# A change to a kernel

A Trainium2 kernel in raw Bass for eight cores. Each change is traced through the code before it is run; then its result is given, and at the end why.

## The inputs

From the reference program:

~~~python
D_MODEL = 1024
BATCH = 16
SEQ = 4096
DEPTH = 1
PLE_DIM = 256
CHUNK = 128
A_WIDTH = 1024
A_GROUPS = 8
A_GROUP_DIM = A_WIDTH // A_GROUPS
B_WIDTH = 1024
B_CONV = 31
FFN_DIM = 2816
FFN_CONV = 3
IN_COLS = 2 * A_WIDTH + 2 * B_WIDTH + 2 * D_MODEL
EPS_RMS = 1e-6
EPS_LN = 1e-5
kernel_name = "hybrid_gmlp_conformer_gated_block"
def setup_inputs(seed: int = 0) -> dict:
    key = jax.random.key(seed)
    ks = jax.random.split(key, 32)
    f32 = jnp.float32
    def nrm(k, shape, scale):
        return jax.random.normal(k, shape, f32) * scale
    def gain(k, shape):
        return 1.0 + 0.01 * jax.random.normal(k, shape, f32)
    L = DEPTH
    return {
        "x": jax.random.normal(ks[0], (BATCH, SEQ, D_MODEL), f32),
        "p": jax.random.normal(ks[1], (DEPTH, BATCH, SEQ, PLE_DIM), f32),
        "g_mix": gain(ks[2], (L, D_MODEL)),
        "w_in": nrm(ks[3], (L, D_MODEL, IN_COLS), D_MODEL ** -0.5),
        "ln_v_g": gain(ks[4], (L, A_WIDTH)),
        "ln_v_b": nrm(ks[5], (L, A_WIDTH), 0.01),
        "w_s": nrm(ks[6], (L, A_GROUPS, CHUNK, CHUNK), CHUNK ** -0.5),
        "b_s": 1.0 + 0.1 * jax.random.normal(ks[7], (L, A_GROUPS, CHUNK), f32),
        "w_a_out": nrm(ks[8], (L, A_WIDTH, D_MODEL), A_WIDTH ** -0.5),
        "conv_b_w": nrm(ks[9], (L, B_CONV, B_WIDTH), B_CONV ** -0.5),
        "conv_b_b": nrm(ks[10], (L, B_WIDTH), 0.01),
        "ln_b_g": gain(ks[11], (L, B_WIDTH)),
        "ln_b_b": nrm(ks[12], (L, B_WIDTH), 0.01),
        "w_b_out": nrm(ks[13], (L, B_WIDTH, D_MODEL), B_WIDTH ** -0.5),
        "w_o": nrm(ks[14], (L, D_MODEL, D_MODEL), D_MODEL ** -0.5),
        "g_ffn": gain(ks[15], (L, D_MODEL)),
        "w_up": nrm(ks[16], (L, D_MODEL, 2 * FFN_DIM), D_MODEL ** -0.5),
        "ffn_conv_w": nrm(ks[17], (L, FFN_CONV, 2 * FFN_DIM), FFN_CONV ** -0.5),
        "ffn_conv_b": nrm(ks[18], (L, 2 * FFN_DIM), 0.01),
        "w_down": nrm(ks[19], (L, FFN_DIM, D_MODEL), FFN_DIM ** -0.5),
        "g_pg": gain(ks[20], (L, D_MODEL)),
        "w_pg": nrm(ks[21], (L, D_MODEL, D_MODEL), D_MODEL ** -0.5),
        "w_ple": nrm(ks[22], (L, PLE_DIM, D_MODEL), PLE_DIM ** -0.5),
        "g_ple": gain(ks[23], (L, D_MODEL)),
        "g_final": gain(ks[24], (D_MODEL,)),
    }
~~~

## The kernel

This version passes the check below. Parts that the changes do not touch are left out, as marked.

~~~python
import numpy as np
import concourse.bass as bass
import concourse.mybir as mybir
from concourse.bass_utils import run_bass_kernel_spmd
F32 = mybir.dt.float32
BF16 = mybir.dt.bfloat16
U8 = mybir.dt.uint8
AF = mybir.ActivationFunctionType
ALU = mybir.AluOpType
D = 1024
FF = 2816
NFC = 22
T = 512
EPS_RMS = 1e-6
EPS_LN = 1e-5
SAME_ENGINE_SYNC = True
OPT_TINY = True
OPT_CAST = True
OPT_SQ = False
# ... lines 20 to 32 stand in the diff
        n = int(np.prod(shape))
        self.nbytes = n * esz
        ap = arena[0:parts, off:off + n * esz].bitcast(dt)
        if len(shape) == 2:
            ap = ap.rearrange("p (a b) -> p a b", a=shape[0])
        elif len(shape) == 3:
            ap = ap.rearrange("p (a b c) -> p a b c", a=shape[0], b=shape[1])
# ... lines 40 to 43 left out
    def r(self, i=None, n=1):
        if i is None:
            return (self.off, self.nbytes)
        return (self.off + i * self.slot_bytes, n * self.slot_bytes)
# ... lines 48 to 55 left out
        assert w is v or (type(v) in (int, float, str, bool) and w == v) or repr(w) == repr(v), ("late-bound closure variable changed", fn.__code__.co_firstlineno)
class Prog:
# ... lines 58 to 61 left out
        self.lastw = {}
        self.readers = {}
        self.dcnt = {}
        self.small_base = small_base
        self.pe_names = []
    def cells(self, rng):
        if isinstance(rng, tuple) and isinstance(rng[0], str):
            return [rng]
        off, n = rng
        g = 32 if off >= self.small_base else 256
        return [("sb", g, c) for c in range(off // g, (off + n - 1) // g + 1)]
    def _deps(self, eng, reads, writes):
        need = {}
        def add(ev):
            if ev is None:
                return
            sem, val, src = ev
            if src == eng and (eng == "pe" or not SAME_ENGINE_SYNC):
                return
            if need.get(sem, 0) < val:
# ... lines 82 to 91 left out
        wd = self.waited[eng]
        for sem, val in need.items():
            if wd.get(sem, 0) < val:
                wd[sem] = val
                out.append((sem, val))
# ... lines 97 to 105 left out
    def op(self, eng, fns, reads, writes, fresh=False, tag=None):
        if not isinstance(fns, (list, tuple)):
            fns = [fns]
        if fresh:
            for w in writes:
                for c in self.cells(w):
                    assert c not in self.lastw or self.readers.get(c), ("overwriting unread data", c)
        waits = self._deps(eng, reads, writes)
        self.cnt[eng] += 1
        ev = (eng, self.cnt[eng], eng)
        self.ops[eng].append((waits, [_snap(f) for f in fns], (eng, 1), tag))
        self._commit(ev, reads, writes)
    def dma(self, sem, fn, reads, writes, eng="sp"):
        waits = self._deps(eng, reads, writes)
        self.dcnt[sem] = self.dcnt.get(sem, 0) + 16
        ev = (sem, self.dcnt[sem], "dma")
        self.ops[eng].append((waits, [_snap(fn)], (sem, 16), None))
        self._commit(ev, reads, writes)
        return ev
    def wait_all(self, eng, evs):
        waits = []
        wd = self.waited[eng]
        for sem, val, _ in evs:
            if wd.get(sem, 0) < val:
                wd[sem] = val
                waits.append((sem, val))
        self.ops[eng].append((waits, [], None, None))
def build_nc(n_seq, tps):
# ... lines 134 to 136 left out
    x_d = nc.dram_tensor("x", [ntok, D], F32, kind="ExternalInput").ap()
    p_d = nc.dram_tensor("p", [ntok, 256], F32, kind="ExternalInput").ap()
    w_in_d = nc.dram_tensor("w_in", [D, 6144], F32, kind="ExternalInput").ap()
    w_a_d = nc.dram_tensor("w_a_out", [D, D], F32, kind="ExternalInput").ap()
    w_b_d = nc.dram_tensor("w_b_out", [D, D], F32, kind="ExternalInput").ap()
    w_o_d = nc.dram_tensor("w_o", [D, D], F32, kind="ExternalInput").ap()
    w_up_d = nc.dram_tensor("w_up", [D, 2 * FF], F32, kind="ExternalInput").ap()
    w_dn_d = nc.dram_tensor("w_down", [FF, D], F32, kind="ExternalInput").ap()
# ... lines 145 to 155 stand in the diff
    arena = nc.alloc_sbuf_tensor("arena", [128, total], U8)
    cur = [0]
    def alloc(nbytes):
        o = cur[0]
        cur[0] += (nbytes + 511) // 512 * 512
        return o
    def buf(shape, dt, off=None):
        esz = 4 if dt == F32 else 2
        n = int(np.prod(shape)) * esz
        if off is None:
            off = alloc(n)
        return Buf(arena, off, shape, dt, esz)
    XBS = [buf([4, 1024], F32) for _ in range(2)]
    HT = buf([8, 512], BF16)
    WS = [buf([4096], BF16) for _ in range(NSLOT)]
    a1 = alloc(24576)
    GUT = buf([8, 512], BF16, a1)
# ... lines 173 to 190 stand in the diff
    OUTB = buf([4, 1024], F32, a2)
    HBT = [buf([1024], BF16) for _ in range(2)]
    JUNK = buf([1024], BF16)
    JUNKF = buf([1024], F32)
    PIN = buf([4, 256], F32)
    PBF = buf([4, 256], BF16)
    PT = buf([2, 512], BF16)
    GPLEB = buf([1024], F32)
    GFINB = buf([1024], F32)
    WST = buf([8, 128], BF16)
# ... lines 201 to 207 stand in the diff
    def sbuf_small(shape, dt=F32):
        esz = 4 if dt == F32 else 2
        n = int(np.prod(shape)) * esz
        o = cur[0]
        cur[0] += (n + 31) // 32 * 32
        return Buf(arena, o, shape, dt, esz)
    CV = sbuf_small([NCV])
    MHALF = sbuf_small([8])
    EPSB = sbuf_small([1])
    NSC = {k: [[sbuf_small([1]) for _ in range(3)] for _ in range(4)] for k in ("n1a", "n1b", "n2", "n3", "fin")}
# ... lines 218 to 223 stand in the diff
    SSP = sbuf_small([8])
    SP4 = sbuf_small([4])
    assert cur[0] <= total, (cur[0], total)
    ps = nc.alloc_psum_tensor("ps", [128, 4096], F32)
    def bank(b):
        return ps[:, b * 512:(b + 1) * 512]
    def bank_bf(b):
        return ps[:, b * 512:(b + 1) * 512].bitcast(BF16)
    P = Prog(small_base)
# ... lines 233 to 239 stand in the diff
    def wsrc(w_ap, c0, ncol):
        v = w_ap.rearrange("(kc p) n -> p kc n", p=128)
        return lambda kc0, nkc, _v=v, _c0=c0, _n=ncol: _v[:, kc0:kc0 + nkc, _c0:_c0 + _n]
    blocks = []
    def add_simple(w_ap, c0, gbase=None, nk=8, k0=0):
        src = wsrc(w_ap, c0, 512)
        pieces = []
        kc = 0
        while kc < nk:
            n = min(2, nk - kc)
            pieces.append((kc, n, 0, 512, (lambda a, b, _s=src, _k0=k0: _s(a + _k0, b))))
            kc += n
# ... lines 252 to 257 stand in the diff
    for i in range(2):
        add_simple(w_in_d, 5120 + 512 * i, CV_GMIX)
        add_simple(w_b_d, 512 * i)
    for i in range(2):
        add_simple(w_o_d, 512 * i)
    sple = w_ple_d.rearrange("(kc p) n -> p kc n", p=128)
    blocks.append(dict(nk=2, ncol=1024, gbase=None,
                       pieces=[(kc, 1, 0, 1024, (lambda a, b, _s=sple: _s[:, a:a + b, :])) for kc in range(2)]))
    for i in range(11):
        sg = wsrc(w_up_d, 256 * i, 256)
        sv = wsrc(w_up_d, FF + 256 * i, 256)
        pieces = []
        for kc in range(0, 8, 4):
            pieces.append((kc, 4, 0, 256, sg))
            pieces.append((kc, 4, 256, 256, sv))
        blocks.append(dict(nk=8, ncol=512, pieces=pieces, gbase=CV_GFFN))
    for tsg in range(2):
        for half in range(2):
            for (k0, nk) in ((0, 8), (8, 8), (16, 6)):
                add_simple(w_dn_d, 512 * half, None, nk=nk, k0=k0)
                if tsg == 1:
                    blocks[-1]["scr"] = len(blocks) - 1 - 6
    for i in range(2):
# ... lines 281 to 287 stand in the diff
    def slot_view(s, blk):
        nk, ncol = blk["nk"], blk["ncol"]
        return WS[s].ap[:, 0:nk * ncol].rearrange("p (k n) -> p k n", k=nk)
# ... lines 291 to 297 stand in the diff
        seen = set()
        for (kc0, nkc, col0, ncl, src) in blk["pieces"]:
            if (col0, ncl) in seen:
                continue
            seen.add((col0, ncl))
            sap = src(0, nk) if blk["nk"] != 2 or ncol != 1024 else src(0, 2)
            P.dma("cvb%d" % b, (lambda e, _o=dstv[:, :, col0:col0 + ncl], _i=sap: e.dma_start(out=_o, in_=_i)),
                  reads=[], writes=[], eng="pool")
        P.lastw[("dr", b)] = ("cvb%d" % b, P.dcnt["cvb%d" % b], "dma")
        P.readers[("dr", b)] = []
    def pump_convert(upto):
        while conv_issued[0] < min(upto, NBLK):
            record_convert(conv_issued[0])
            conv_issued[0] += 1
    def record_load(n):
        tile_i, b = divmod(n, NBLK)
        s = n % NSLOT
        blk = blocks[b]
        nel = blk["nk"] * blk["ncol"]
# ... lines 317 to 322 stand in the diff
    def pump():
        while wstate["issued"] < nblk_total and wstate["issued"] <= wstate["released"] + NSLOT:
            record_load(wstate["issued"])
            wstate["issued"] += 1
    wnext = [0]
    def get_block():
        n = wnext[0]
        wnext[0] += 1
        pump()
        assert wstate["issued"] > n, "weight block not loadable (slot not released)"
        blk = blocks[n % NBLK]
        s = n % NSLOT
        return n, slot_view(s, blk), (WS[s].off, blk["nk"] * blk["ncol"] * 2)
    def release(n):
        assert n == wstate["released"] + 1, (n, wstate["released"])
        wstate["released"] = n
        pump()
    def mm_group(bk, pairs, reads, out_ap=None, first=True, last=True, tag=None):
        o = bank(bk) if out_ap is None else out_ap
        fns = []
# ... lines 343 to 362 left out
    def norm_apply(xbuf, ts, kind, tag, scale=True):
# ... lines 364 to 366 left out
        bk = next_bank()
        pv = bank_bf(bk).rearrange("p (c t) -> p c t", c=8)
        fns = [(lambda e, c=c: e.transpose(pv[:, c, :], hb.ap[:, c * 128:(c + 1) * 128], IDENT.ap)) for c in range(8)]
        P.op("pe", fns, reads=[hb.r(), IDENT.r()], writes=[("ps", bk)], fresh=True, tag=tag)
        gb = {"n1a": CV_GMIX, "n1b": CV_GMIX, "n2": CV_GFFN, "n3": CV_GPG}[kind]
        for c in range(8):
            if c < 4 or not OPT_D:
                P.op("act", (lambda e, c=c: e.activation(out=HT.ap[:, c, ts * 128:(ts + 1) * 128], in_=pv[:, c, :], func=AF.Identity,
                                                         scale=cvcol(gb, c))),
                     reads=[("ps", bk), CV.r()], writes=[(HT.off + c * 1024 + ts * 256, 256)])
            else:
# ... lines 378 to 390 stand in the diff
    fin = P.dcnt["cst"]
    for c in list(P.lastw):
        ev = P.lastw[c]
        if ev[0] == "cst":
            P.lastw[c] = ("cst", fin, "dma")
    P.op("pool", (lambda e: e.memset(ONES.ap, 1.0)), reads=[], writes=[ONES.r()])
    P.op("pool", (lambda e: e.memset(ONESB.ap, 1.0)), reads=[], writes=[ONESB.r()])
    P.op("pool", (lambda e: e.memset(MHALF.ap, -0.5)), reads=[], writes=[MHALF.r()])
    P.op("pool", (lambda e: e.memset(EPSB.ap, EPS_LN)), reads=[], writes=[EPSB.r()])
    P.op("pool", (lambda e: e.affine_select(out=IDENT.ap, in_=ONESB.ap, pattern=[[-1, 128]], compare_op=ALU.is_equal,
# ... lines 401 to 403 left out
    P.op("pool", (lambda e: e.affine_select(out=wsm, in_=wst_stage, pattern=[[0, 8], [1, 128]], compare_op=ALU.is_ge,
                                            fill=0.0, base=0, channel_multiplier=-1)),
         reads=[(GV.off, 4096)], writes=[(GV.off + 4096, 4096)])
    P.op("dve", (lambda e: e.tensor_copy(out=WST.ap, in_=wsm)), reads=[(GV.off + 4096, 4096)], writes=[WST.r()])
    wsm2 = arena[:, GV.off + 4096:GV.off + 8192].bitcast(F32)
    for h in range(2):
        P.op("pe", [lambda e, h=h: e.matmul(bank(h), lhsT=ONES.ap, rhs=wsm2[:, h * 512:(h + 1) * 512], start=True, stop=True)],
             reads=[(GV.off + 4096, 4096), ONES.r()], writes=[("ps", h)])
    for g in range(8):
# ... lines 413 to 419 stand in the diff
        P.dma("xl%d" % (ti % 2), (lambda e: e.dma_start(out=xb.ap, in_=x_d[ti * T:(ti + 1) * T, :].rearrange("(ts p) d -> p ts d", p=128))),
              reads=[], writes=[xb.r()])
    def n1kind(ti):
        return "n1a" if ti % 2 == 0 else "n1b"
    def load_p(ti):
        P.dma("pl", (lambda e: e.dma_start(out=PIN.ap, in_=p_d[ti * T:(ti + 1) * T, :].rearrange("(ts p) d -> p ts d", p=128))),
# ... lines 426 to 429 left out
    for ts in range(4):
        norm_stats(XBS[0], ts, n1kind(0))
    for ts in range(4):
        norm_apply(XBS[0], ts, n1kind(0), "n1T")
    for ti in range(ntile):
        tt = ti % tps
# ... lines 436 to 442 stand in the diff
        vb = [get_block(), get_block()]
        def v_ts(ts):
# ... lines 445 to 451 stand in the diff
                                                                             in_=bank(bk), func=AF.Gelu)),
                     reads=[("ps", bk)], writes=[GV.r(ts % 2)])
            bn, mv, lv = BN[ts % 2], MV[ts % 2], LV[ts % 2]
            for half in range(2):
                P.op("dve", (lambda e, gv=gv, half=half, bn=bn: e.bn_stats(out=bn.ap[:, half * 6:(half + 1) * 6],
                                                                          in_=gv[:, half * 512:(half + 1) * 512])),
                     reads=[GV.r(ts % 2)], writes=[bn.r()])
            P.op("dve", (lambda e, bn=bn, mv=mv: e.bn_aggr(out=mv.ap, in_=bn.ap)), reads=[bn.r()], writes=[mv.r()])
            P.op("dve", (lambda e, mv=mv, lv=lv: e.tensor_scalar(out=lv.ap[:, 0:1], in0=mv.ap[:, 1:2], scalar1=EPS_LN,
# ... lines 461 to 464 left out
            P.op("dve", (lambda e, gv=gv, mv=mv, lv=lv, ts=ts: e.tensor_scalar(out=NBF.ap[:, ts, :], in0=gv, scalar1=mv.ap[:, 0:1],
                                                                            scalar2=lv.ap[:, 1:2], op0=ALU.subtract, op1=ALU.mult)),
                 reads=[GV.r(ts % 2), mv.r(), lv.r()], writes=[NBF.r(ts)])
        for ts in range(4):
            v_ts(ts)
        release(vb[0][0])
        release(vb[1][0])
        bk = next_bank()
        pv = bank_bf(bk).rearrange("p (c t) -> p c t", c=2)
        fns = [(lambda e, ts=ts, kc=kc, pv=pv: e.transpose(pv[:, kc, ts * 128:(ts + 1) * 128], PBF.ap[:, ts, kc * 128:(kc + 1) * 128], IDENT.ap))
# ... lines 475 to 553 stand in the diff
                fns.append(lambda e, o=o, g=g, ts=ts: e.matmul(o, lhsT=NBF.ap[:, ts, g * 128:(g + 1) * 128], rhs=WST.ap[:, g, :],
                                                              start=True, stop=True))
            P.op("pe", fns, reads=[NBF.r(), WST.r()], writes=[("ps", bk)], fresh=True, tag="mix")
            q = g % 2
            bv = bank(bk).rearrange("p (a t) -> p a t", a=4)
            tv = SQ.ap[:, q, :].rearrange("p (a t) -> p a t", a=4)
            bb = BSB.ap[:, g:g + 1, :].broadcast_to([128, 4, 128])
            P.op("dve", (lambda e, bv=bv, tv=tv, bb=bb, g=g: e.scalar_tensor_tensor(out=tv, in0=bv, scalar=cvcol(CV_LNVG, g), in1=bb,
                                                                                   op0=ALU.mult, op1=ALU.add)),
                 reads=[("ps", bk), BSB.r(g), CV.r()], writes=[SQ.r(q)])
            P.op("dve", (lambda e, g=g, q=q: e.tensor_tensor(out=UMT.ap[:, g, :], in0=SQ.ap[:, q, :], in1=GUT.ap[:, g, :], op=ALU.mult)),
                 reads=[SQ.r(q), GUT.r(g)], writes=[UMT.r(g)])
        def u_blk(blk_i, with_mix):
            n, wv, wr = get_block()
            for j in range(4):
                bk = next_bank()
                mm_group(bk, [(wv[:, kc, j * 128:(j + 1) * 128], HT.ap[:, kc, :]) for kc in range(8)], reads=[HT.r(), wr], tag="u")
                c = blk_i * 4 + j
                P.op("act", (lambda e, c=c, bk=bk: e.activation(out=GUT.ap[:, c, :], in_=bank(bk), func=AF.Gelu)),
                     reads=[("ps", bk)], writes=[GUT.r(c)])
                if with_mix:
                    mix_g(j)
# ... lines 576 to 593 stand in the diff
                    bg = next_bank()
# ... lines 595 to 603 stand in the diff
                                 first=True, last=False, tag="yout")
                        mm_group(by, [(ww[:, kc, j * 128:(j + 1) * 128], ACT_T.ap[:, kc, :]) for kc in range(6, 8)], reads=[ACT_T.r(6, 2), wrw],
                                 first=False, last=True, tag="yout")
                    else:
# ... lines 608 to 624 stand in the diff
        out_branch(SCT, True)
        wo = [get_block(), get_block()]
        for ts in range(4):
            wbk = {}
            if ts == 0:
                for half in range(2):
                    n, wv, wr = wo[half]
                    wbk[half] = next_bank()
                    mm_group(wbk[half], [(MGT.ap[:, kc, 0:128], wv[:, kc, :]) for kc in range(6)], reads=[MGT.r(0, 6), wr],
                             first=True, last=False, tag="wo")
            for half in range(2):
                n, wv, wr = wo[half]
                if ts == 0:
                    bk = wbk[half]
                    mm_group(bk, [(MGT.ap[:, kc, 0:128], wv[:, kc, :]) for kc in range(6, 8)], reads=[MGT.r(6, 2), wr],
                             first=False, last=True, tag="wo")
# ... lines 641 to 655 left out
        n, wv, wr = get_block()
        for ts in range(4):
# ... lines 658 to 667 left out
        for i in range(11):
            n, wv, wr = get_block()
            for q in range(2):
                j = 2 * i + q
                accs = []
                for which in range(2):
# ... lines 674 to 681 left out
                    P.op("act", (lambda e, acc=acc, bk=bk, w2=w2, jj=jj: e.activation(out=acc, in_=bank(bk), func=AF.Identity,
                                                                                   scale=w2, bias=cvcol(CV_FCB, jj))),
# ... lines 684 to 708 left out
        for ts in range(4):
# ... lines 710 to 714 left out
        P.op("pool", (lambda e: e.tensor_tensor(out=SP4.ap, in0=SP4.ap, in1=MHALF.ap[:, 0:4], op=ALU.pow)),
             reads=[SP4.r(), MHALF.r()], writes=[SP4.r()])
        for ts in range(4):
            P.op("dve", (lambda e, ts=ts: e.scalar_tensor_tensor(out=PEN.ap[:, ts, :], in0=PEN.ap[:, ts, :], scalar=SP4.ap[:, ts:ts + 1],
                                                                in1=GPLEB.ap, op0=ALU.mult, op1=ALU.mult)),
                 reads=[PEN.r(ts), SP4.r(), GPLEB.r()], writes=[PEN.r(ts)])
        if ti + 1 < ntile:
            for ts in range(4):
                norm_stats(XBS[(ti + 1) % 2], ts, n1kind(ti + 1))
# ... lines 724 to 733 stand in the diff
                        mm_group(bks[ts], [(HMT.ap[:, k0 + kc, ts * 128:(ts + 1) * 128], wv[:, kc, :]) for kc in range(nk)],
                                 reads=[HMT.r(k0, nk), wr], first=(k0 == 0), last=(k0 == 16), tag="down")
                        if k0 == 16:
                            xs = XB.ap[:, ts, half * 512:(half + 1) * 512]
                            P.op("dve", (lambda e, xs=xs, bk=bks[ts]: e.tensor_tensor(out=xs, in0=xs, in1=bank(bk), op=ALU.add)),
                                 reads=[("ps", bks[ts]), XB.r(ts)], writes=[XB.r(ts)])
                            if half == 1:
                                norm_stats(XB, ts, "n3")
                    release(n)
# ... lines 743 to 749 left out
        def pg_ts(ts):
            for half in range(2):
                n, wv, wr = wpg[half]
# ... lines 753 to 787 left out
        for ts in range(4):
            norm_stats(XB, ts, "fin")
        for ts in range(4):
# ... lines 791 to 800 left out
    with contextlib.ExitStack() as es:
# ... lines 802 to 804 left out
        def replay(e, key):
            for waits, fns, inc, tag in P.ops[key]:
# ... lines 807 to 818 left out
        def _(e):
            replay(e, "sp")
        @block.tensor
        def _(e):
            replay(e, "pe")
        @block.scalar
        def _(e):
            replay(e, "act")
        @block.vector
        def _(e):
            replay(e, "dve")
        @block.gpsimd
        def _(e):
            replay(e, "pool")
    return nc
def prep_shared(inp):
    f = lambda a: np.ascontiguousarray(np.asarray(a, dtype=np.float32))
# ... lines 836 to 854 stand in the diff
    x = np.asarray(inputs["x"], dtype=np.float32)
    p = np.asarray(inputs["p"], dtype=np.float32)[0]
    bsz, seq, _ = x.shape
    ncores = 8
    n_seq = bsz // ncores
    tps = seq // T
# ... lines 861 to 871 left out
~~~

## The check

Each version is built for the chip and then run in the instruction-level simulator with its race detector on. The run must end, and the outputs must be finite and agree with the reference within bounds. A version can fail by a data race, a semaphore race, a deadlock, NaN or inf, wrong values, a read of memory that it has not written, or a refusal by the build. The simulator fills memory that was never written with NaN and refuses most reads of bytes that still belong to an earlier tile.

## Change 1, to the kernel above

~~~diff
--- before.py
+++ after.py
@@ -20,13 +20,16 @@
 OPT_D = False
 NSLOT = 5
 NSTG = 2
-CV_GMIX, CV_GFFN, CV_GPG, CV_LNBG, CV_LNBB, CV_CBB = 0, 8, 16, 24, 32, 40
-CV_CBW = 48
-CV_FCW = CV_CBW + 8 * 31
+CV_GMIX, CV_GFFN, CV_GPG = 0, 8, 16
+CV_FCW = 24
 CV_FCB = CV_FCW + 3 * 44
 CV_LNVG = CV_FCB + 44
 CV_LNVB = CV_LNVG + 8
 NCV = CV_LNVB + 8
+PH = 4
+NU = 36
+NCONV = 9
+R_PLE, R_FIN, R_LNBG, R_LNBB, R_CBB = range(5)
 class Buf:
     def __init__(self, arena, off, shape, dt, esz, parts=128):
         self.off, self.shape, self.esz = off, tuple(shape), esz
@@ -145,11 +148,12 @@
     w_pg_d = nc.dram_tensor("w_pg", [D, D], F32, kind="ExternalInput").ap()
     w_ple_d = nc.dram_tensor("w_ple", [256, D], F32, kind="ExternalInput").ap()
     cv_d = nc.dram_tensor("cv", [128, NCV], F32, kind="ExternalInput").ap()
-    rows_d = nc.dram_tensor("rows", [4, D], F32, kind="ExternalInput").ap()
+    rows_d = nc.dram_tensor("rows", [5, D], F32, kind="ExternalInput").ap()
     bs_d = nc.dram_tensor("bs", [1, 1024], F32, kind="ExternalInput").ap()
     wst_d = nc.dram_tensor("wst", [128, 8, 128], F32, kind="ExternalInput").ap()
     out_d = nc.dram_tensor("out", [ntok, D], F32, kind="ExternalOutput").ap()
-    NBLK = 44
+    wt_d = nc.dram_tensor("wt", [128, 32 * NU], F32, kind="ExternalInput").ap()
+    NBLK = 44 + NCONV
     scr_d = nc.dram_tensor("wscr", [NBLK, 128, 4096], BF16, kind="Internal").ap()
     total = nc.sbuf_bytes_remaining - 64
     total -= total % 64
@@ -173,18 +177,20 @@
     UMT = buf([8, 512], BF16, a1 + 8192)
     NBF = buf([4, 1024], BF16, a1 + 16384)
     HMT = buf([22, 512], BF16, a1)
-    MGT = buf([8, 512], BF16, a1)
-    GLUT = buf([8, 542], BF16)
+    SCT = buf([8, 512], BF16, a1)
+    MGT = buf([8, 512], BF16, a1 + 8192)
+    SIL = buf([4, 1024], BF16, a1 + 16384)
+    GP = buf([32, 136], BF16)
     a2 = alloc(20480)
-    CB = buf([8, 512], F32, a2)
+    CO = buf([4, 1024], F32, a2)
+    TB = buf([2, 512], F32, a2)
     SQ = buf([2, 512], F32, a2 + 16384)
     PEN = buf([4, 1024], F32, a2)
     SG = buf([2, 512], F32, a2 + 16384)
-    STAT = buf([3, 512], F32)
-    SCT = buf([8, 512], BF16)
     a3 = alloc(16384)
     T1 = buf([8, 512], F32, a3)
     GV = buf([2, 1024], F32, a3)
+    GS = buf([8, 4, 128], BF16, a3 + 8192)
     ACC = buf([4, 512], F32, a3)
     GEL = buf([2, 512], F32, a3 + 8192)
     SGP = buf([2, 512], F32, a3 + 12288)
@@ -201,7 +207,11 @@
     IDENT = buf([128], BF16)
     ONESB = buf([128], BF16)
     ONES = buf([128], F32)
-    DG = [buf([128], BF16) for _ in range(8)]
+    LNBG = buf([1024], F32)
+    LNBB = buf([1024], F32)
+    CBBR = buf([1024], F32)
+    WT = buf([32 * NU], BF16)
+    DELTA = buf([32], BF16)
     BSB = buf([8, 128], F32)
     small_base = cur[0]
     cur[0] = small_base
@@ -218,6 +228,9 @@
     BN = [sbuf_small([12]) for _ in range(2)]
     MV = [sbuf_small([2]) for _ in range(2)]
     LV = [sbuf_small([2]) for _ in range(2)]
+    BNB = [sbuf_small([12]) for _ in range(4)]
+    MVB = [sbuf_small([2]) for _ in range(4)]
+    LVB = [sbuf_small([2]) for _ in range(4)]
     HAL = sbuf_small([2, 44])
     HC = sbuf_small([2, 44])
     TMPH = sbuf_small([44])
@@ -233,7 +246,7 @@
     bank_rr = [0]
     def next_bank():
         b = bank_rr[0]
-        bank_rr[0] = (b + 1) % 6
+        bank_rr[0] = (b + 1) % 8
         return b
     def cvcol(base, j):
         return CV.ap[:, base + j:base + j + 1]
@@ -252,6 +265,8 @@
         blocks.append(dict(nk=nk, ncol=512, pieces=pieces, gbase=gbase))
     for c0 in (1024, 1536, 2048, 3072, 2560, 3584, 0, 512):
         add_simple(w_in_d, c0, CV_GMIX)
+    for i in range(NCONV):
+        blocks.append(dict(nk=32, ncol=128, gbase=None, pieces=[], conv=i))
     for i in range(2):
         add_simple(w_in_d, 4096 + 512 * i, CV_GMIX)
         add_simple(w_a_d, 512 * i)
@@ -281,7 +296,7 @@
         add_simple(w_pg_d, 512 * i, CV_GPG)
     assert len(blocks) == NBLK
     sem_names = ["pe", "act", "dve", "pool", "cst", "xl0", "xl1", "pl", "os"] + \
-        ["wl%d" % i for i in range(NSLOT)] + ["cvb%d" % i for i in range(NBLK)]
+        ["wl%d" % i for i in range(NSLOT)] + ["cvb%d" % i for i in range(NBLK)] + ["gp0", "gp1", "wt"]
     sems = {}
     nblk_total = NBLK * ntile
     wstate = dict(issued=0, released=-1, stg=0, ceng=0)
@@ -291,7 +306,7 @@
     conv_issued = [0]
     def record_convert(b):
         blk = blocks[b]
-        if blk.get("scr", b) != b:
+        if blk.get("scr", b) != b or "conv" in blk:
             return
         nk, ncol = blk["nk"], blk["ncol"]
         dstv = scr_d[b, :, 0:nk * ncol].rearrange("p (k n) -> p k n", k=nk)
@@ -317,6 +332,16 @@
         srange = (WS[s].off, nel * 2)
         if tile_i == 0:
             pump_convert(b + 9)
+        if "conv" in blk and tile_i == 0:
+            r0 = blk["conv"] * 128
+            P.op("dve", (lambda e, _o=WS[s].ap.rearrange("p (u c) -> p u c", c=32),
+                         _i=WT.ap[:, r0:r0 + 128].rearrange("p (u c) -> p u c", c=1).broadcast_to([128, 128, 32]),
+                         _d=DELTA.ap.rearrange("p (u c) -> p u c", u=1).broadcast_to([128, 128, 32]):
+                         e.tensor_tensor(out=_o, in0=_i, in1=_d, op=ALU.mult)),
+                 reads=[WT.r(), DELTA.r()], writes=[srange])
+            P.dma("cvb%d" % b, (lambda e, _o=scr_d[b, :, :], _i=WS[s].ap: e.dma_start(out=_o, in_=_i)),
+                  reads=[srange], writes=[("dr", b)])
+            return
         sb = blk.get("scr", b)
         P.dma("wl%d" % s, (lambda e, _o=WS[s].ap[:, 0:nel], _i=scr_d[sb, :, 0:nel]: e.dma_start(out=_o, in_=_i)),
               reads=[("dr", sb)], writes=[srange])
@@ -378,13 +403,14 @@
                 P.op("dve", (lambda e, c=c: e.tensor_scalar(out=HT.ap[:, c, ts * 128:(ts + 1) * 128], in0=pv[:, c, :],
                                                             scalar1=cvcol(gb, c), scalar2=None, op0=ALU.mult)),
                      reads=[("ps", bk), CV.r()], writes=[(HT.off + c * 1024 + ts * 256, 256)])
+    P.dma("wt", (lambda e: e.dma_start(out=WT.ap, in_=wt_d[:, :])), reads=[], writes=[WT.r()], eng="pool")
     pump_convert(9)
     cst_evs = []
     def cdma(out_ap, in_ap, wr):
         cst_evs.append(P.dma("cst", (lambda e, _o=out_ap, _i=in_ap: e.dma_start(out=_o, in_=_i)), reads=[], writes=[wr]))
     cdma(CV.ap, cv_d[:, :], CV.r())
-    cdma(GPLEB.ap, rows_d[2:3, :].partition_broadcast(128), GPLEB.r())
-    cdma(GFINB.ap, rows_d[3:4, :].partition_broadcast(128), GFINB.r())
+    for row, dst in ((R_PLE, GPLEB), (R_FIN, GFINB), (R_LNBG, LNBG), (R_LNBB, LNBB), (R_CBB, CBBR)):
+        cdma(dst.ap, rows_d[row:row + 1, :].partition_broadcast(128), dst.r())
     cdma(arena[:, BSB.off:BSB.off + 4096].bitcast(F32), bs_d[0:1, :].partition_broadcast(128), BSB.r())
     wst_stage = arena[:, GV.off:GV.off + 4096].bitcast(F32).rearrange("p (g t) -> p g t", g=8)
     cdma(wst_stage, wst_d[:, :, :], (GV.off, 4096))
@@ -413,7 +439,11 @@
         P.op("dve", (lambda e, g=g: e.scalar_tensor_tensor(out=BSB.ap[:, g, :], in0=bank(g // 4)[:, (g % 4) * 128:(g % 4 + 1) * 128],
                                                           scalar=cvcol(CV_LNVB, g), in1=BSB.ap[:, g, :], op0=ALU.mult, op1=ALU.add)),
              reads=[("ps", g // 4), BSB.r(g), CV.r()], writes=[BSB.r(g)])
-    onesrow = arena[0:1, ONES.off:ONES.off + 512].bitcast(F32)
+    P.op("dve", (lambda e: e.tensor_tensor(out=DELTA.ap, in0=IDENT.ap[:, 0:32], in1=IDENT.ap[:, 32:64], op=ALU.add)),
+         reads=[IDENT.r()], writes=[DELTA.r()])
+    for i in range(2, 4):
+        P.op("dve", (lambda e, i=i: e.tensor_tensor(out=DELTA.ap, in0=DELTA.ap, in1=IDENT.ap[:, 32 * i:32 * i + 32], op=ALU.add)),
+             reads=[DELTA.r(), IDENT.r()], writes=[DELTA.r()])
     out_evs = []
     def load_x(ti):
         xb = XBS[ti % 2]
@@ -436,7 +466,7 @@
         r0 = ti * T
         XB = XBS[ti % 2]
         if tt == 0:
-            P.op("pool", (lambda e: e.memset(GLUT.ap[:, :, 0:30], 0.0)), reads=[], writes=[GLUT.r()])
+            P.op("pool", (lambda e: e.memset(GP.ap[:, :, 0:8], 0.0)), reads=[], writes=[("gph",)])
             P.op("pool", (lambda e: e.memset(HC.ap, 0.0)), reads=[], writes=[HC.r()])
         if ti + 1 < ntile:
             load_x(ti + 1)
@@ -445,7 +475,7 @@
             gv = GV.ap[:, ts % 2, :]
             for half in range(2):
                 n, wv, wr = vb[half]
-                bk = (6 + half) if ts == 0 else next_bank()
+                bk = next_bank()
                 mm_group(bk, [(HT.ap[:, kc, ts * 128:(ts + 1) * 128], wv[:, kc, :]) for kc in range(8)],
                          reads=ht_ts(ts) + [wr], tag="v")
                 P.op("act", (lambda e, gv=gv, half=half, bk=bk: e.activation(out=gv[:, half * 512:(half + 1) * 512],
@@ -475,79 +505,40 @@
                for ts in range(4) for kc in range(2)]
         P.op("pe", fns, reads=[PBF.r(), IDENT.r()], writes=[("ps", bk)], fresh=True, tag="pT")
         P.op("act", (lambda e, pv=pv: e.copy(out=PT.ap, in_=pv)), reads=[("ps", bk)], writes=[PT.r()])
-        def build_diag(idx):
-            dg = DG[idx % 8]
-            P.op("dve", (lambda e: e.tensor_scalar(out=dg.ap, in0=IDENT.ap, scalar1=cvcol(CV_CBW, idx), scalar2=None, op0=ALU.mult)),
-                 reads=[IDENT.r(), CV.r()], writes=[dg.r()])
+        def spread(h):
+            gsem = "gp%d" % h
+            c0 = 4 * h
+            for i in range(PH):
+                for q in range(4):
+                    dst = GP.ap[32 * i:32 * i + 32, :, :].rearrange("p (c q) n -> p c q n", q=4)[:, c0:c0 + 4, q, 8:136]
+                    src = GS.ap[32 * q:32 * q + 32, c0:c0 + 4, i, :]
+                    P.dma(gsem, (lambda e, dst=dst, src=src: e.dma_start(out=dst, in_=src)),
+                          reads=[GS.r(c0, 4)], writes=[("gp", i, h, q)])
+            for i in range(PH):
+                for q in range(4):
+                    P.lastw[("gp", i, h, q)] = (gsem, P.dcnt[gsem], "dma")
+        def gp_keys(h):
+            return [("gp", i, h, q) for i in range(PH) for q in range(4)]
         for blk_i in range(2):
-            if blk_i == 1:
-                for idx in range(8):
-                    build_diag(idx)
             na, wa, wra = get_block()
             ng, wg, wrg = get_block()
             for j in range(4):
                 c = blk_i * 4 + j
-                bka = 6 if c == 0 else next_bank()
+                bka = next_bank()
                 mm_group(bka, [(wa[:, kc, j * 128:(j + 1) * 128], HT.ap[:, kc, :]) for kc in range(8)], reads=[HT.r(), wra], tag="a")
-                bkg = 7 if c == 0 else next_bank()
+                bkg = next_bank()
                 mm_group(bkg, [(wg[:, kc, j * 128:(j + 1) * 128], HT.ap[:, kc, :]) for kc in range(8)], reads=[HT.r(), wrg], tag="gl")
                 q = c % 2
                 P.op("act", (lambda e, q=q, bkg=bkg: e.activation(out=SQ.ap[:, q, :], in_=bank(bkg), func=AF.Sigmoid)),
                      reads=[("ps", bkg)], writes=[SQ.r(q)])
-                P.op("dve", (lambda e, q=q, c=c, bka=bka: e.tensor_tensor(out=GLUT.ap[:, c, 30:542], in0=bank(bka), in1=SQ.ap[:, q, :],
-                                                                         op=ALU.mult)),
-                     reads=[("ps", bka), SQ.r(q)], writes=[GLUT.r(c)])
+                P.op("dve", (lambda e, q=q, c=c, bka=bka: e.tensor_tensor(out=GS.ap[:, c, :, :], in0=bank(bka).rearrange("p (n i) -> p i n", i=PH),
+                                                                         in1=SQ.ap[:, q, :].rearrange("p (n i) -> p i n", i=PH), op=ALU.mult)),
+                     reads=[("ps", bka), SQ.r(q)], writes=[GS.r(c)])
             release(na)
             release(ng)
-        def lnc_pre(c):
-            P.op("dve", (lambda e, c=c: e.tensor_tensor(out=CB.ap[:, c, :], in0=CB.ap[:, c, :], in1=RSTD, op=ALU.mult)),
-                 reads=[CB.r(c), STAT.r(2)], writes=[CB.r(c)])
-            P.op(("pool" if c % 2 == 0 else "dve"), (lambda e, c=c: e.tensor_tensor(out=CB.ap[:, c, :], in0=CB.ap[:, c, :], in1=MEAN, op=ALU.add)),
-                 reads=[CB.r(c), STAT.r(0)], writes=[CB.r(c)])
-        def lnc_silu(c):
-            P.op("act", (lambda e, c=c: e.activation(out=SCT.ap[:, c, :], in_=CB.ap[:, c, :], func=AF.Silu,
-                                                     scale=cvcol(CV_LNBG, c), bias=cvcol(CV_LNBB, c))),
-                 reads=[CB.r(c), CV.r()], writes=[SCT.r(c)])
-        pend_stats = None
-        def stats_mm(c, first, last):
-            P.op("pe", [lambda e, c=c, first=first, last=last: e.matmul(bank(6), lhsT=ONES.ap, rhs=CB.ap[:, c, :], start=first, stop=last)],
-                 reads=[CB.r(c), ONES.r()], writes=[("ps", 6)], tag="stats")
-            P.op("pe", [lambda e, c=c, first=first, last=last: e.matmul(bank(7), lhsT=ONES.ap, rhs=SQ.ap[:, c % 2, :], start=first, stop=last)],
-                 reads=[SQ.r(c % 2), ONES.r()], writes=[("ps", 7)])
-        for c in range(8):
+            spread(blk_i)
+        def mix_g(g):
             bk = next_bank()
-            for k in range(31):
-                dg = DG[(c * 31 + k) % 8]
-                if c * 31 + k >= 8:
-                    build_diag(c * 31 + k)
-                P.op("pe", [lambda e, dg=dg, c=c, k=k, bk=bk: e.matmul(bank(bk), lhsT=dg.ap, rhs=GLUT.ap[:, c, k:k + 512],
-                                                                     start=(k == 0), stop=(k == 30))],
-                     reads=[dg.r(), GLUT.r(c)], writes=[("ps", bk)], tag=("conv" if k == 0 else None))
-            if pend_stats is not None:
-                stats_mm(pend_stats, pend_stats == 0, False)
-            P.op("act", (lambda e, c=c, bk=bk: e.activation(out=CB.ap[:, c, :], in_=bank(bk), func=AF.Identity, bias=cvcol(CV_CBB, c))),
-                 reads=[("ps", bk), CV.r()], writes=[CB.r(c)])
-            P.op("act", (lambda e, c=c: e.activation(out=SQ.ap[:, c % 2, :], in_=CB.ap[:, c, :], func=AF.Square)),
-                 reads=[CB.r(c)], writes=[SQ.r(c % 2)])
-            pend_stats = c
-        stats_mm(7, False, True)
-        P.op("pool", (lambda e: e.tensor_copy(out=GLUT.ap[:, :, 0:30], in_=GLUT.ap[:, :, 512:542])), reads=[GLUT.r()], writes=[GLUT.r()])
-        MEAN, VAR, RSTD = STAT.ap[:, 0, :], STAT.ap[:, 1, :], STAT.ap[:, 2, :]
-        P.op("dve", (lambda e: e.tensor_scalar(out=MEAN, in0=bank(6), scalar1=1.0 / D, scalar2=None, op0=ALU.mult)),
-             reads=[("ps", 6)], writes=[STAT.r(0)])
-        if OPT_SQ:
-            P.op("act", (lambda e: e.activation(out=VAR, in_=bank(6), func=AF.Square, scale=1.0 / D)), reads=[("ps", 6)], writes=[STAT.r(1)])
-        else:
-            P.op("dve", (lambda e: e.tensor_tensor(out=VAR, in0=MEAN, in1=MEAN, op=ALU.mult)), reads=[STAT.r(0)], writes=[STAT.r(1)])
-        P.op("dve", (lambda e: e.scalar_tensor_tensor(out=VAR, in0=bank(7), scalar=1.0 / D, in1=VAR, op0=ALU.mult, op1=ALU.subtract)),
-             reads=[("ps", 7), STAT.r(1)], writes=[STAT.r(1)])
-        P.op("act", (lambda e: e.activation(out=VAR, in_=VAR, func=AF.Sqrt, bias=EPSB.ap, scale=1.0)),
-             reads=[STAT.r(1), EPSB.r()], writes=[STAT.r(1)])
-        P.op("dve", (lambda e: e.reciprocal(out=RSTD, in_=VAR)), reads=[STAT.r(1)], writes=[STAT.r(2)])
-        P.op("dve", (lambda e: e.scalar_tensor_tensor(out=MEAN, in0=MEAN, scalar=-1.0, in1=RSTD, op0=ALU.mult, op1=ALU.mult)),
-             reads=[STAT.r(0), STAT.r(2)], writes=[STAT.r(0)])
-        def mix_g(g):
-            bk = (6 + g) if g < 2 else next_bank()
             fns = []
             for ts in range(4):
                 o = bank(bk)[:, ts * 128:(ts + 1) * 128]
@@ -576,18 +567,80 @@
                     if j >= 1:
                         mix_g(4 + j - 1)
             return n
-        for c in range(4):
-            lnc_pre(c)
         release(u_blk(0, False))
         release(u_blk(1, True))
         mix_g(7)
-        for c in range(4, 8):
-            lnc_pre(c)
+        cblk = {}
+        def conv_block(b):
+            if b not in cblk:
+                cblk[b] = get_block()
+            return cblk[b]
+        for c in range(8):
+            bk = next_bank()
+            bv = bank(bk).rearrange("p (j c) -> p j c", j=PH)
+            for q in range(4):
+                g = 4 * c + q
+                fns = []
+                rd = {}
+                for k in range(9):
+                    b, mi = divmod(g * 9 + k, 32)
+                    n, wv, wr = conv_block(b)
+                    rd[b] = (wr[0] + mi * 256, 256) if b not in rd else (rd[b][0], rd[b][1] + 256)
+                    w_k = wv[:, mi, :].rearrange("p (j c) -> p j c", j=PH)
+                    fns.append(lambda e, o=bv[:, :, 32 * q:32 * q + 32], l=GP.ap[:, g, 8 - k:136 - k], r=w_k, k=k:
+                               e.matmul(o, lhsT=l, rhs=r, start=(k == 0), stop=(k == 8)))
+                P.op("pe", fns, reads=gp_keys(c // 4) + [("gph",)] + list(rd.values()), writes=[("ps", bk)], fresh=(q == 0), tag="conv")
+                for b in sorted(cblk):
+                    if (b + 1) * 32 <= (g + 1) * 9 and cblk[b][0] > wstate["released"]:
+                        release(cblk[b][0])
+            bb = CBBR.ap[:, c * 128:(c + 1) * 128].rearrange("p (j c) -> p j c", j=1).broadcast_to([128, PH, 128])
+            P.op("dve", (lambda e, c=c, bv=bv, bb=bb: e.tensor_tensor(out=CO.ap[:, :, c * 128:(c + 1) * 128], in0=bv, in1=bb, op=ALU.add)),
+                 reads=[("ps", bk), CBBR.r()], writes=[(CO.off + j * 4096 + c * 512, 512) for j in range(PH)])
+            if c % 4 == 3:
+                h = c // 4
+                for j in range(PH):
+                    P.op("dve", (lambda e, j=j, h=h: e.bn_stats(out=BNB[j].ap[:, h * 6:(h + 1) * 6], in_=CO.ap[:, j, h * 512:(h + 1) * 512])),
+                         reads=[(CO.off + j * 4096 + h * 2048, 2048)], writes=[BNB[j].r()])
+        P.op("pool", (lambda e: e.tensor_copy(out=GP.ap[:, :, 0:8], in_=GP.ap[:, :, 128:136])),
+             reads=gp_keys(0) + gp_keys(1), writes=[("gph",)])
+        def ln_j(j):
+            bn, mv, lv = BNB[j], MVB[j], LVB[j]
+            P.op("dve", (lambda e, bn=bn, mv=mv: e.bn_aggr(out=mv.ap, in_=bn.ap)), reads=[bn.r()], writes=[mv.r()])
+            P.op("dve", (lambda e, mv=mv, lv=lv: e.tensor_scalar(out=lv.ap[:, 0:1], in0=mv.ap[:, 1:2], scalar1=EPS_LN,
+                                                              scalar2=None, op0=ALU.add)),
+                 reads=[mv.r()], writes=[lv.r()])
+            P.op("pool", (lambda e, lv=lv: e.tensor_tensor(out=lv.ap[:, 1:2], in0=lv.ap[:, 0:1], in1=MHALF.ap[:, 0:1], op=ALU.pow)),
+                 reads=[lv.r(), MHALF.r()], writes=[lv.r()])
+        def ln_apply(j):
+            mv, lv = MVB[j], LVB[j]
+            P.op("dve", (lambda e, mv=mv, j=j: e.scalar_tensor_tensor(out=CO.ap[:, j, :], in0=CO.ap[:, j, :], scalar=mv.ap[:, 0:1], in1=LNBG.ap,
+                                                                     op0=ALU.subtract, op1=ALU.mult)),
+                 reads=[CO.r(j), mv.r(), LNBG.r()], writes=[CO.r(j)])
+            P.op("dve", (lambda e, lv=lv, j=j: e.scalar_tensor_tensor(out=CO.ap[:, j, :], in0=CO.ap[:, j, :], scalar=lv.ap[:, 1:2], in1=LNBB.ap,
+                                                                     op0=ALU.mult, op1=ALU.add)),
+                 reads=[CO.r(j), lv.r(), LNBB.r()], writes=[CO.r(j)])
+        def ln_silu(j):
+            P.op("act", (lambda e, j=j: e.activation(out=SIL.ap[:, j, :], in_=CO.ap[:, j, :], func=AF.Silu)),
+                 reads=[CO.r(j)], writes=[SIL.r(j)])
+        def sil_transpose(c2):
+            bk = next_bank()
+            pv = bank_bf(bk).rearrange("p (c j n) -> p c j n", c=2, j=PH)
+            fns = [(lambda e, c=c, j=j, pv=pv: e.transpose(pv[:, c, j, :], SIL.ap[:, j, (2 * c2 + c) * 128:(2 * c2 + c + 1) * 128], IDENT.ap))
+                   for c in range(2) for j in range(PH)]
+            P.op("pe", fns, reads=[SIL.r(), IDENT.r()], writes=[("ps", bk)], fresh=True, tag="silT")
+            dst = SCT.ap[:, 2 * c2:2 * c2 + 2, :].rearrange("p c (n j) -> p c n j", j=PH)
+            src = pv.rearrange("p c j n -> p c n j")
+            if c2 % 2 == 0:
+                P.op("act", (lambda e, dst=dst, src=src: e.copy(out=dst, in_=src)), reads=[("ps", bk)], writes=[SCT.r(2 * c2, 2)])
+            else:
+                P.op("dve", (lambda e, dst=dst, src=src: e.tensor_copy(out=dst, in_=src)), reads=[("ps", bk)], writes=[SCT.r(2 * c2, 2)])
+        for j in range(PH):
+            ln_j(j)
         def out_branch(ACT_T, is_b):
             for blk_i in range(2):
                 if blk_i == 1 and not is_b:
-                    for c in range(8):
-                        lnc_silu(c)
+                    for j in range(PH):
+                        ln_silu(j)
                 ngt, wgt, wrgt = get_block()
                 nw, ww, wrw = get_block()
                 def gate(j):
@@ -595,9 +648,15 @@
                     mm_group(bg, [(wgt[:, kc, j * 128:(j + 1) * 128], HT.ap[:, kc, :]) for kc in range(8)], reads=[HT.r(), wrgt], tag="gate")
                     return bg
                 bgs = {0: gate(0), 1: gate(1), 2: gate(2)}
+                if is_b and blk_i == 0:
+                    for c2 in range(4):
+                        sil_transpose(c2)
                 for j in range(4):
                     m = blk_i * 4 + j
                     bg = bgs[j]
+                    q = m % 2
+                    P.op("act", (lambda e, q=q, bg=bg: e.activation(out=SG.ap[:, q, :], in_=bank(bg), func=AF.Sigmoid)),
+                         reads=[("ps", bg)], writes=[SG.r(q)])
                     by = next_bank()
                     if m == 0:
                         mm_group(by, [(ww[:, kc, j * 128:(j + 1) * 128], ACT_T.ap[:, kc, :]) for kc in range(6)], reads=[ACT_T.r(0, 6), wrw],
@@ -608,17 +667,16 @@
                         mm_group(by, [(ww[:, kc, j * 128:(j + 1) * 128], ACT_T.ap[:, kc, :]) for kc in range(8)], reads=[ACT_T.r(), wrw], tag="yout")
                     if j + 3 < 4:
                         bgs[j + 3] = gate(j + 3)
-                    q = m % 2
-                    P.op("act", (lambda e, q=q, bg=bg: e.activation(out=SG.ap[:, q, :], in_=bank(bg), func=AF.Sigmoid)),
-                         reads=[("ps", bg)], writes=[SG.r(q)])
                     if not is_b:
                         P.op("dve", (lambda e, q=q, m=m, by=by: e.tensor_tensor(out=T1.ap[:, m, :], in0=bank(by), in1=SG.ap[:, q, :], op=ALU.mult)),
                              reads=[("ps", by), SG.r(q)], writes=[T1.r(m)])
+                        if blk_i == 0:
+                            ln_apply(j)
                     else:
-                        P.op("dve", (lambda e, q=q, m=m, by=by: e.tensor_tensor(out=STAT.ap[:, q, :], in0=bank(by), in1=SG.ap[:, q, :], op=ALU.mult)),
-                             reads=[("ps", by), SG.r(q)], writes=[STAT.r(q)])
-                        P.op("dve", (lambda e, q=q, m=m: e.tensor_tensor(out=MGT.ap[:, m, :], in0=T1.ap[:, m, :], in1=STAT.ap[:, q, :], op=ALU.add)),
-                             reads=[T1.r(m), STAT.r(q)], writes=[MGT.r(m)])
+                        P.op("dve", (lambda e, q=q, m=m, by=by: e.tensor_tensor(out=TB.ap[:, q, :], in0=bank(by), in1=SG.ap[:, q, :], op=ALU.mult)),
+                             reads=[("ps", by), SG.r(q)], writes=[TB.r(q)])
+                        P.op("dve", (lambda e, q=q, m=m: e.tensor_tensor(out=MGT.ap[:, m, :], in0=T1.ap[:, m, :], in1=TB.ap[:, q, :], op=ALU.add)),
+                             reads=[T1.r(m), TB.r(q)], writes=[MGT.r(m)])
                 release(ngt)
                 release(nw)
         out_branch(UMT, False)
@@ -724,10 +782,7 @@
         for tsg in range(2):
             tss = (2 * tsg, 2 * tsg + 1)
             for half in range(2):
-                if tsg == 0 and half == 0:
-                    bks = {tss[0]: 6, tss[1]: 7}
-                else:
-                    bks = {ts: next_bank() for ts in tss}
+                bks = {ts: next_bank() for ts in tss}
                 for (k0, nk) in ((0, 8), (8, 8), (16, 6)):
                     n, wv, wr = get_block()
                     for ts in tss:
@@ -836,19 +891,21 @@
     col8 = lambda v: f(v).reshape(8, 128).T
     cv = np.concatenate([
         col8(inp["g_mix"][0]), col8(inp["g_ffn"][0]), col8(inp["g_pg"][0]),
-        col8(inp["ln_b_g"][0]), col8(inp["ln_b_b"][0]), col8(inp["conv_b_b"][0]),
-        f(inp["conv_b_w"][0]).reshape(31, 8, 128).transpose(2, 1, 0).reshape(128, 8 * 31),
         f(inp["ffn_conv_w"][0]).reshape(3, 44, 128).transpose(2, 0, 1).reshape(128, 3 * 44),
         f(inp["ffn_conv_b"][0]).reshape(44, 128).T,
         col8(inp["ln_v_g"][0]), col8(inp["ln_v_b"][0]),
     ], axis=1)
     assert cv.shape == (128, NCV)
-    rows = np.stack([f(inp["ln_v_g"][0]), f(inp["ln_v_b"][0]), f(inp["g_ple"][0]), f(inp["g_final"])], axis=0)
+    rows = np.stack([f(inp["g_ple"][0]), f(inp["g_final"]), f(inp["ln_b_g"][0]), f(inp["ln_b_b"][0]), f(inp["conv_b_b"][0])], axis=0)
+    wcb = f(inp["conv_b_w"][0])
+    wt = np.zeros((PH, 32, 32, NU), np.float32)
+    for i in range(PH):
+        wt[i, :, :, i:i + 31] = wcb[::-1].reshape(31, 32, 32).transpose(2, 1, 0)
     return {
         "w_in": f(inp["w_in"][0]), "w_a_out": f(inp["w_a_out"][0]), "w_b_out": f(inp["w_b_out"][0]),
         "w_o": f(inp["w_o"][0]), "w_up": f(inp["w_up"][0]), "w_down": f(inp["w_down"][0]),
         "w_pg": f(inp["w_pg"][0]), "w_ple": f(inp["w_ple"][0]),
-        "cv": f(cv), "rows": f(rows), "bs": f(inp["b_s"][0]).reshape(1, 1024),
+        "cv": f(cv), "rows": f(rows), "wt": f(wt).reshape(128, 32 * NU), "bs": f(inp["b_s"][0]).reshape(1, 1024),
         "wst": f(np.transpose(f(inp["w_s"][0]), (2, 0, 1))),
     }
 def kernel(**inputs):
~~~

### Trace

1. Hunks in order.
- Constants: CV loses LNBG, LNBB, CBB, CBW; PH=4, NU=36, NCONV=9.
- DRAM: `rows` [5,D], `wt` [128,1152], NBLK 53.
- Buffers: SCT at a1, MGT a1+8192, SIL a1+16384; GP [32,136] bf16; CO, TB at a2; GS at a3+8192; LNBG, LNBB, CBBR, WT, DELTA, BNB, MVB, LVB.
- `next_bank` cycles over 8; fixed banks 6 and 7 go.
- Nine conv blocks at indices 8..16; semaphores gp0, gp1, wt.
- `record_load` builds conv blocks on dve in tile 0 and stores them on cvb.
- `spread` DMAs GS to GP; new conv, LayerNorm, transposes; the sigmoid moves before `by`.
- Host builds `wt`.

2. Space. GLUT 8672 rounds to 8704, GP is 8704. STAT 6144, SCT 8192 and DG 4096 go, 18432 in all. LNBG, LNBB, CBBR 12288, WT 2560, DELTA 512 come, 15360 in all. CV shrinks by 272 columns. The total falls.

3. Convolution arithmetic. GS[p,c,i,n] holds channel 128c+p, token 4n+i. `spread` puts partitions 32q.. of phase i into GP partitions 32i.., group g=4c+q, columns 8+n. Matmul k takes `GP.ap[:, g, 8 - k:136 - k]`, so output partition n sees token 4(n-k)+i. Output token 4n+j therefore needs lag 4k+j-i. Flat weight matrix g*9+k starts at WT column 36g+4k, so u=4k+j. The host sets wt[i,cc,g,i+t]=w[30-t], so t=u-i=4k+j-i, the lag, and lag t takes w[30-t]. The old code took tap k at column t+k with 30 halo columns, lag 30-k. The two agree. i+31 ≤ 34 fits in 36. DELTA[p,c]=1 where p%32==c. 288 matrices make 9 blocks of 32; 9*128=1152 columns of WT.

4. Block release in the conv loop. g=0 uses block 0, matrices 0..8. g=3 uses 27..35, blocks 0 and 1; 32 ≤ 36 releases block 0. g=31 ends at 288 and releases block 8. Releases are consecutive. `rd` gives contiguous 256-byte ranges per block. WT and DELTA are written in the setup, and the first conv block (n=8) is issued only after `released` reaches 3, inside the tile loop, with both declared as reads.

5. cvb semaphores. `record_convert` returns early for conv blocks, so cvb8..cvb16 each carry one store, value 16; tile 1 loads read ("dr", b) and wait for it. The store reads `srange`, so the slot's next writer waits on it.

6. PSUM flags in the conv. Four groups q share one bank, each opening with start=True. Group q ends at k=8 before group q+1 starts; the Trainium skill, PSUM — Partial Sum Buffer, says first_mm clears bits and leaves data, and matmuls land in issue order. Finished columns survive. Output is [128,4,32] at strides 128, legal fp32.

7. Banks in out_branch(SCT, True), block 0. Gates take b, b+1, b+2; transposes b+3..b+6; j=0 `by` b+7, gate(3) wraps to b. The sigmoid of bank b is now recorded before it, so the reuse is ordered. j=1 `by` is b+1, read by the sigmoid just recorded; j=2 b+2 likewise; j=3 reads b and takes b+3, already copied. No unread bank is overwritten. In the down loop two banks stay open with no `next_bank` call shown between their groups.

8. Aliases tracked by byte cells. SCT overlays GUT after mix_g(7); SIL overlays NBF after the mixes; MGT overlays UMT after branch A; TB overlays CO after `ln_silu`. ln_apply(0..3) runs in branch A block 0, ln_silu at block 1, transposes in branch B. All use arena ranges, so `_deps` orders them. GS overlays T1[4..7]; `spread` declares `reads=[GS.r(c0, 4)]`, so T1 writes wait on gp. Whether dma readers commit their events is in lines left out.

9. The gp semaphores: can a wait fall on a partial count? Sixteen DMAs share gp0, ending at 256 in tile 0; `lastw` is rewritten to `P.dcnt[gsem]`, so conv matmuls wait for 256. The readers list for GS cells is not rewritten, but every one of the 16 DMAs reads the same cells `GS.r(c0, 4)`, and `add` keeps the largest value per semaphore, so a later writer needs 256 if all readers are kept or only the last. In tile 1, DMA (i,h,q) writes key ("gp",i,h,q) whose last writer is (gp0, 256), a full count, plus pe and pool readers. No partial wait appears. Tile 1's GS writes on dve follow T1 writes already ordered after 256.

10. The halo, key ("gph",). `memset(GP.ap[:, :, 0:8])` writes gph; conv matmuls read it; the pool copy writes it after all conv readers and reads gp_keys, so columns 128..136 have landed, and the next `spread` waits on that copy as reader. The memset at a new sequence follows the copy on pool with SAME_ENGINE_SYNC. Columns 8..136 are written for all 128 partitions and 32 groups before the first read: group g needs h=c//4, matching `gp_keys(c // 4)`. The halo and DMA regions are disjoint: bytes 0..16 against 16..272 of each 272-byte row.

11. Does `cells` accept the new keys? ("gph",) and ("gp",i,h,q) begin with a string and are returned whole. `fresh=(q == 0)` checks only the bank, read earlier.

12. Operand legality. The `wt` DMA casts fp32 to bf16 and is issued on pool, as the Trainium skill, DMA: Bandwidth & Descriptors, requires for casts. `spread` is bf16 to bf16 on sp, partition step in dim 0, runs of 256 bytes. The GS multiply and the CO add each take one PSUM input. The stationary GP slice starts at element 8-k, 2-byte aligned, which element alignment allows. Transposes write unit-step runs of 128 bf16, 1024 per bank. The SCT copy reads PSUM bf16 and writes SBUF with three free dims, token 4n+j. Both SBUF inputs of the conv-block multiply start at partition 0.

13. Neighbours and closures. bn_stats writes both halves of BNB[j] before bn_aggr; lv column 0 precedes the pool pow, column 1 follows. (x-mean)*g*rstd+b is the LayerNorm over 1024 channels. `sil_transpose` closes over c2, a function argument that does not change. The removed stats chain takes waits on STAT, DG and banks 6 and 7, none of which has a remaining user in the printed lines. The cst DMAs grow in number and are still raised to `fin`. Weights and GS are bf16, as DG and GLUT were; CO stays fp32.

14. Weighing. No certain fault follows from the printed lines. The riskiest new access is the sixteen DMAs per gp semaphore feeding the conv matmuls, closed by `P.lastw[("gp", i, h, q)] = (gsem, P.dcnt[gsem], "dma")` and by the common `GS.r(c0, 4)` read range. Remaining risk is a builder refusal of the multi-dimensional matmul patterns or a semaphore complaint. The version is expected to pass.

Verdict before the run: it passes the check (chance of passing: 66 in 100).

### Result

The version passed the check. It also gave the right result on a Trainium2 chip.

## Why change 1 passed

A near version failed with a data race:

~~~text
PsumBankConflict: PSUM bank conflict (core 0): DVE READ(ps) and the earlier Activation READ(ps) both use PSUM bank 0, partitions 0-31, and nothing orders them: the earlier instruction is Activation instruction #74 and engine DVE is only synchronized with Activation instructions through #73.
Prior Instruction I-33720 : ACT TensorCopy out=[dt.bfloat16@arena_set+40960:[[106368, 128], [1, 512]]] in=[dt.bfloat16@ps_set:[[8192, 128], [1, 128], [128, 4]]]  update:S[s_act]++1
Current Instruction I-41777 : DVE TensorCopy out=[dt.bfloat16@arena_set+41472:[[106368, 128], [1, 512]]] in=[dt.bfloat16@ps_set+512:[[8192, 128], [1, 128], [128, 4]]]  update:S[s_dve]++1
~~~

From that version to this one:

~~~diff
--- before.py
+++ after.py
@@ -629,11 +629,10 @@
                    for c in range(2) for j in range(PH)]
             P.op("pe", fns, reads=[SIL.r(), IDENT.r()], writes=[("ps", bk)], fresh=True, tag="silT")
-            for c in range(2):
-                dst = SCT.ap[:, 2 * c2 + c, :].rearrange("p (n j) -> p n j", j=PH)
-                src = pv[:, c, :, :].rearrange("p j n -> p n j")
-                if c == 0:
-                    P.op("act", (lambda e, dst=dst, src=src: e.copy(out=dst, in_=src)), reads=[("ps", bk)], writes=[SCT.r(2 * c2 + c)])
-                else:
-                    P.op("dve", (lambda e, dst=dst, src=src: e.tensor_copy(out=dst, in_=src)), reads=[("ps", bk)], writes=[SCT.r(2 * c2 + c)])
+            dst = SCT.ap[:, 2 * c2:2 * c2 + 2, :].rearrange("p c (n j) -> p c n j", j=PH)
+            src = pv.rearrange("p c j n -> p c n j")
+            if c2 % 2 == 0:
+                P.op("act", (lambda e, dst=dst, src=src: e.copy(out=dst, in_=src)), reads=[("ps", bk)], writes=[SCT.r(2 * c2, 2)])
+            else:
+                P.op("dve", (lambda e, dst=dst, src=src: e.tensor_copy(out=dst, in_=src)), reads=[("ps", bk)], writes=[SCT.r(2 * c2, 2)])
         for j in range(PH):
             ln_j(j)
~~~

The tightest place is the evacuation of each `silT` bank in `sil_transpose`. The rule comes from the Trainium skill, PSUM — Partial Sum Buffer: two different engines on one bank and quadrant at once raise `PSUM_COLLISION`, reads against reads and disjoint columns included. The message states the same rule.

The near version read each bank twice, `e.copy` on act for `c == 0` and `e.tensor_copy` on dve for the other half. Both declared `reads=[("ps", bk)]` and wrote different SCT slots, so each waited for the transposes and not for the other; the message shows DVE synchronized with Activation only through #73, while the copy is #74. Both input patterns, `[1, 128], [128, 4]`, match `src` as `p n j`, at `ps_set` and `ps_set+512`: one half is 4 × 128 = 512 bf16 elements, and both halves lie in bank 0.

This version keeps it right with `if c2 % 2 == 0:`. One instruction, `dst = SCT.ap[:, 2 * c2:2 * c2 + 2, :]`, reads both halves, so each bank has one reader; act and dve overlap only on different banks from `next_bank()`. The next matmul into the bank declares `writes=[("ps", bk)]` and follows that reader. The near version on a chip: not run.

The trace in hindsight. No step decided the real risk: the trace ranked the gp semaphores first and never asked how many engines read one `silT` bank. Steps 7 and 12 passed the SCT copy for bank order and operand legality only.

Step 2's "DG 4096 go, 18432 in all" holds: each DG is 256 bytes, rounded to 512 by `alloc`, and 8 × 512 = 4096. Step 13 is false in saying that banks 6 and 7 have no remaining user: `bank_rr[0] = (b + 1) % 8` now hands both of them out.

Steps 8 and 9 rested on reader handling in left-out lines; step 7's down loop calls `norm_stats`, whose body is also left out. The pass settles the closing doubts: the build accepted the matmul patterns, and no semaphore race was reported.

To carry over. When a change evacuates a PSUM bank with copies shared between act and dve, count the engines that read each bank and quadrant: a tracker that orders only writes leaves two readers unordered, and disjoint columns do not make that safe.
